# A change to a kernel

A Trainium2 kernel in Tile. Each change is traced through the code before it is run; then its result is given, and at the end why.

## The inputs

From the reference program:

~~~python
D_MODEL = 1024
BATCH = 1
SEQ = 1024
DEPTH = 1
D_MIX = D_MODEL
SB_HEADS = 8
SB_HEAD_DIM = 64
D_SB = SB_HEADS * SB_HEAD_DIM
D_RG = D_MIX - D_SB
RG_BLOCKS = 8
RG_BLOCK_DIM = D_RG // RG_BLOCKS
CONV_WIDTH = 4
RG_C = 8.0
D_IN_PROJ = 3 * D_SB + 2 * D_RG
Q_BLOCK = 128
PEER_HEADS = 8
PEER_N_KEYS = 128
PEER_N_EXPERTS = PEER_N_KEYS * PEER_N_KEYS
PEER_D_KEY = 256
PEER_HALF = PEER_D_KEY // 2
PEER_TOPK = 16
TOKEN_CHUNK = 128
EPS = 1e-6
kernel_name = "hymba_stickbreak_rglru_peer"
_drawn_inputs = setup_inputs
def setup_inputs(seed: int = 0) -> dict:
    key = jax.random.key(seed)
    ks = jax.random.split(key, 24)
    f32 = jnp.float32
    def nrm(k, shape, scale):
        return jax.random.normal(k, shape, f32) * scale
    def gain(k, shape):
        return 1.0 + 0.02 * jax.random.normal(k, shape, f32)
    u_a = jax.random.uniform(ks[11], (DEPTH, D_RG), f32, 0.9, 0.999)
    a_base = u_a ** (1.0 / RG_C)
    rg_lambda = jnp.log(a_base) - jnp.log1p(-a_base)
    return {
        "x": jax.random.normal(ks[0], (BATCH, SEQ, D_MODEL), f32),
        "norm_mix": gain(ks[1], (DEPTH, D_MODEL)),
        "w_in": nrm(ks[2], (DEPTH, D_MODEL, D_IN_PROJ), D_MODEL ** -0.5),
        "q_norm": gain(ks[3], (DEPTH, SB_HEAD_DIM)),
        "k_norm": gain(ks[4], (DEPTH, SB_HEAD_DIM)),
        "conv_w": nrm(ks[5], (DEPTH, CONV_WIDTH, D_RG), CONV_WIDTH ** -0.5),
        "conv_b": nrm(ks[6], (DEPTH, D_RG), 0.01),
        "rg_w_a": nrm(ks[7], (DEPTH, RG_BLOCKS, RG_BLOCK_DIM, RG_BLOCK_DIM), RG_BLOCK_DIM ** -0.5),
        "rg_b_a": nrm(ks[8], (DEPTH, D_RG), 0.01),
        "rg_w_x": nrm(ks[9], (DEPTH, RG_BLOCKS, RG_BLOCK_DIM, RG_BLOCK_DIM), RG_BLOCK_DIM ** -0.5),
        "rg_b_x": nrm(ks[10], (DEPTH, D_RG), 0.01),
        "rg_lambda": rg_lambda,
        "out_norm_sb": gain(ks[12], (DEPTH, D_SB)),
        "out_norm_rg": gain(ks[13], (DEPTH, D_RG)),
        "w_out": nrm(ks[14], (DEPTH, D_MIX, D_MODEL), D_MIX ** -0.5),
        "norm_ffn": gain(ks[15], (DEPTH, D_MODEL)),
        "peer_w_query": nrm(ks[16], (DEPTH, D_MODEL, PEER_HEADS, PEER_D_KEY), D_MODEL ** -0.5),
        "peer_sub_keys": nrm(ks[17], (DEPTH, PEER_HEADS, 2, PEER_N_KEYS, PEER_HALF), PEER_HALF ** -0.5),
        "peer_u": nrm(ks[18], (DEPTH, PEER_N_EXPERTS, D_MODEL), D_MODEL ** -0.5),
        "peer_v": nrm(ks[19], (DEPTH, PEER_N_EXPERTS, D_MODEL), PEER_HEADS ** -0.5),
    }
def setup_inputs(seed=0):
    import zlib
    import numpy as np
    out = dict(_drawn_inputs(seed))
    spreads = {}
    factors = {'q_norm': 4.887,
     'k_norm': 5.635,
     'rg_b_a': 24.264,
     'rg_b_x': 8.0,
     'out_norm_sb': 10.563,
     'out_norm_rg': 10.247,
     'norm_ffn': 10.064}
    for name, (base, spread) in spreads.items():
        noise = np.random.default_rng([zlib.crc32(name.encode()), seed]).standard_normal(out[name].shape)
        drawn = base * np.exp(spread * noise) if base else spread * noise
        out[name] = __import__('jax').numpy.asarray(drawn.astype(out[name].dtype))
    for name, factor in factors.items():
        out[name] = (out[name] * factor).astype(out[name].dtype)
    return out
~~~

## The kernel

This version passes the check below.

~~~python
from contextlib import ExitStack
import concourse.bass as bass
import concourse.tile as tile
from concourse import mybir
from concourse._compat import with_exitstack
F32 = mybir.dt.float32
F32R = mybir.dt.float32r
BF16 = mybir.dt.bfloat16
I32 = mybir.dt.int32
U32 = mybir.dt.uint32
AF = mybir.ActivationFunctionType
OP = mybir.AluOpType
AX = mybir.AxisListType
PSUM = bass.MemoryType.PSUM
P = 128
S = 1024
D = 1024
DK = D // P
H = 8
HD = 64
EPS = 1e-6
NEG = -3.0e38
TOPK = 16
NSLOT = 128
NT = S // P
V_GMIX, V_QG, V_KG, V_CW, V_CB, V_BA, V_BX, V_LAM = 0, 8, 9, 10, 26, 30, 34, 38
N_VEC = 42
@with_exitstack
def layer(ctx, tc, x, w_in, w_out, w_q, vecs, rows, rga, rgx, skT, eu, ev, out,
          groups=((0, 1), (2, 3), (4, 5), (6, 7)), dbg=None):
    nc = tc.nc
    dbg = dbg or {}
    cp = ctx.enter_context(tc.tile_pool(name="consts", bufs=1))
    keep = ctx.enter_context(tc.tile_pool(name="keep", bufs=1))
    vec = cp.tile([P, N_VEC], F32, name="vec")
    nc.sync.dma_start(vec, vecs)
    ffn_row = cp.tile([P, D], F32, name="ffn_row")
    nc.sync.dma_start(ffn_row, rows[0:1, 0:D].to_broadcast([P, D]))
    sb_row = cp.tile([P, 512], F32, name="sb_row")
    nc.sync.dma_start(sb_row, rows[0:1, D:D + 512].to_broadcast([P, 512]))
    rg_g = cp.tile([P, 4], F32, name="rg_g")
    nc.sync.dma_start(rg_g, rows[0, D + 512:D + 1024].rearrange("(k p) -> p k", p=P))
    wab = []
    for nm, src in (("wa", rga), ("wx", rgx)):
        w = cp.tile([P, 4, P], F32, name=nm)
        nc.vector.memset(w, 0.0)
        for s in range(2):
            nc.sync.dma_start(w[s * 64:(s + 1) * 64, :, s * 64:(s + 1) * 64], src[s * 64:(s + 1) * 64])
        wab.append(w)
    ji = cp.tile([P, P], I32, name="ji")
    nc.gpsimd.iota(ji, pattern=[[1, P]], base=0, channel_multiplier=-1)
    ident = cp.tile([P, P], F32, name="ident")
    nc.vector.tensor_scalar(ident, ji, 0.0, None, op0=OP.is_equal)
    ident_b = cp.tile([P, P], BF16, name="ident_b")
    nc.vector.tensor_scalar(ident_b, ji, 0.0, None, op0=OP.is_equal)
    cmask = cp.tile([P, P], BF16, name="cmask")
    nc.vector.tensor_scalar(cmask, ji, 0.0, -1.0e30, op0=OP.is_ge, op1=OP.mult)
    ones = cp.tile([P, P], F32, name="ones")
    nc.vector.memset(ones, 1.0)
    zero = cp.tile([P, 1], F32, name="zero")
    nc.vector.memset(zero, 0.0)
    eps = cp.tile([P, 1], F32, name="eps")
    nc.vector.memset(eps, EPS)
    i16 = cp.tile([P, 16], BF16, name="i16")
    ii16 = cp.tile([P, 16], I32, name="ii16")
    nc.gpsimd.iota(ii16, pattern=[[1, 16]], base=0, channel_multiplier=0)
    nc.vector.tensor_copy(i16, ii16)
    qkg = cp.tile([P, 2], F32, name="qkg")
    nc.vector.tensor_scalar(qkg[:, 0:1], vec[:, V_QG:V_QG + 1], 0.125, None, op0=OP.mult)
    nc.vector.tensor_copy(qkg[:, 1:2], vec[:, V_KG:V_KG + 1])
    lam = vec[:, V_LAM:V_LAM + 4]
    sp = cp.tile([P, 4, 4], F32, name="sp")
    nc.scalar.activation(sp[:, 0], lam, AF.Abs)
    nc.scalar.activation(sp[:, 1], sp[:, 0], AF.Exp, scale=-1.0)
    nc.scalar.activation(sp[:, 2], sp[:, 1], AF.Ln, bias=ones[:, 0:1])
    nc.vector.tensor_scalar(sp[:, 3], lam, -1.0, 0.0, op0=OP.mult, op1=OP.max)
    cs = cp.tile([P, 2, 4], F32, name="cs")
    nc.vector.tensor_tensor(cs[:, 1], sp[:, 2], sp[:, 3], op=OP.add)
    nc.vector.tensor_scalar(cs[:, 0], cs[:, 1], -8.0, None, op0=OP.mult)
    nc.vector.tensor_scalar(cs[:, 1], cs[:, 1], 8.0, None, op0=OP.mult)
    kT = keep.tile([P, 4, S], F32, name="kT")
    vt = keep.tile([P, NT, 512], F32, name="vt")
    xr_tail = keep.tile([P, 4, 3], F32, name="xr_tail")
    nc.vector.memset(xr_tail, 0.0)
    hs_tail = keep.tile([P, 4, 1], F32, name="hs_tail")
    nc.vector.memset(hs_tail, 0.0)
    ps = ctx.enter_context(tc.tile_pool(name="ps", bufs=1, space=PSUM))
    gat = ctx.enter_context(tc.tile_pool(name="gat", bufs=1))
    wp = ExitStack()
    stream = wp.enter_context(tc.tile_pool(name="stream", bufs=1))
    wk = wp.enter_context(tc.tile_pool(name="wk", bufs=1))
    dr = ctx.enter_context(tc.tile_pool(name="dr", bufs=1, space=bass.MemoryType.DRAM))
    x1d = [dr.tile([P, D], F32, name=f"x1d{i}") for i in range(NT)]
    h2d = [dr.tile([P, D], F32, name=f"h2d{i}") for i in range(NT)]
    def bank(name, tag="mm", bufs=4):
        return ps.tile([P, 512], F32, tag=tag, name=name, bufs=bufs)
    def big(name, cols=D, dtype=F32):
        return wk.tile([P, cols], dtype, tag="A", name=name, bufs=8)
    def half(name, cols=512):
        return wk.tile([P, cols], F32, tag="B", name=name, bufs=8)
    def split(hi, lo, src):
        nc.scalar.activation(hi, src, AF.Copy)
        nc.vector.tensor_tensor(lo, src, hi.bitcast(F32), op=OP.subtract)
    def stream_w(w, c0, nc_, k0, nk, name):
        raw = stream.tile([P, nk, nc_], F32, tag="wraw", name=name + "r", bufs=2)
        nc.sync.dma_start(raw, w[k0 * P:(k0 + nk) * P, c0:c0 + nc_].rearrange("(k p) n -> p k n", p=P))
        hi = stream.tile([P, nk, nc_], F32R, tag="whi", name=name + "h", bufs=3)
        lo = stream.tile([P, nk, nc_], F32R, tag="wlo", name=name + "l", bufs=3)
        split(hi, lo, raw)
        return hi, lo
    def rstd_of(ss, n):
        nc.scalar.activation(ss, ss, AF.Sqrt, scale=1.0 / n, bias=eps[:ss.shape[0], 0:1])
        nc.vector.reciprocal(ss, ss)
    def mm3(dst, a, b, first=True, last=True):
        n = len(a)
        i = 0
        for u, v in ((1, 0), (0, 1), (0, 0)):
            for k in range(n):
                nc.tensor.matmul(dst, a[k][u], b[k][v], start=first and i == 0, stop=last and i == 3 * n - 1)
                i += 1
    def tokens_mm(act, tiles_n, w, c0, name):
        acc = [bank(name) for _ in range(tiles_n)]
        for q in range(2):
            wh, wl = stream_w(w, c0, 256, 4 * q, 4, name)
            wr = [(wh[:, k, :], wl[:, k, :]) for k in range(4)]
            for i in range(tiles_n):
                al = [(act[0][:, 4 * q + k, i * P:(i + 1) * P], act[1][:, 4 * q + k, i * P:(i + 1) * P]) for k in range(4)]
                mm3(acc[i][:, :256], al, wr, first=q == 0, last=q == 1)
        return acc
    def chans_mm(act, T, w, c0, name):
        wh, wl = stream_w(w, c0, P, 0, DK, name)
        dst = bank(name)
        mm3(dst[:, :T], [(wh[:, k, :], wl[:, k, :]) for k in range(DK)],
            [(act[0][:, k, :], act[1][:, k, :]) for k in range(DK)])
        return dst
    def norm_T(xt, row, act, t, k0, nk, h):
        n = nk * P
        ss = wk.tile([P, 1], F32, tag="ss", name="ss", bufs=6)
        sq = big("sq")
        nc.scalar.activation(sq[:, :n], xt, AF.Square, accum_out=ss)
        rstd_of(ss, n)
        nc.vector.scalar_tensor_tensor(h, xt, ss, row, op0=OP.mult, op1=OP.mult)
        for c in range(nk // 4):
            pt = ps.tile([P, 4, P], F32, tag="tp", name="pt", bufs=2)
            for k in range(4):
                nc.tensor.transpose(pt[:, k, :], h[:, (4 * c + k) * P:(4 * c + k + 1) * P], ident)
            d = slice(k0 + 4 * c, k0 + 4 * c + 4)
            split(act[0][:, d, t * P:(t + 1) * P], act[1][:, d, t * P:(t + 1) * P], pt)
    topk_out = {}
    def group(g, tiles):
        n = len(tiles)
        T = n * P
        t0 = tiles[0] * P
        gp = ExitStack()
        gw = gp.enter_context(tc.tile_pool(name=f"gw{g}", bufs=1))
        act = [gw.tile([P, DK, T], F32R, name=f"act{i}") for i in range(2)]
        org = gw.tile([P, 4, T], F32, name="org")
        qT = gw.tile([P, 4, T], F32, name="qT")
        mix_row = big("mix_row")
        nc.sync.dma_start(mix_row, rows[0:1, 2 * D:3 * D].to_broadcast([P, D]))
        for i, tl in enumerate(tiles):
            xt = big("xt")
            nc.sync.dma_start(xt, x[tl * P:(tl + 1) * P, :])
            norm_T(xt, mix_row, act, i, 0, 8, big("hrow"))
        for c in (2, 3, 0, 1, 4, 5):
            isv, isk, cc = c >= 4, c // 2 == 1, c % 2
            acc = tokens_mm(act, n, w_in, c * 256, "pq")
            if isv:
                for i, tl in enumerate(tiles):
                    nc.scalar.activation(vt[:, tl, cc * 256:(cc + 1) * 256], acc[i][:, :256], AF.Copy)
                continue
            st = wk.tile([P, n * 4], F32, tag="qkst", name="qkst", bufs=2)
            raw = big("qkraw").rearrange("p (a c) -> p a c", c=256)
            for i in range(n):
                sq = half("qksq")
                nc.scalar.activation(sq[:, :256], acc[i][:, :256], AF.Square)
                nc.scalar.activation(raw[:, i, :], acc[i][:, :256], AF.Copy)
                nc.vector.tensor_reduce(st[:, 4 * i:4 * i + 4], sq[:, :256].rearrange("p (h d) -> p h d", d=HD), axis=AX.X, op=OP.add)
            rstd_of(st, HD)
            rv = raw[:, :n, :].rearrange("p a (h d) -> p (a h) d", d=HD)
            nc.vector.tensor_tensor(rv, rv, st[:, :, None].to_broadcast([P, n * 4, HD]), op=OP.mult)
            dst, off = (kT, t0) if isk else (qT, 0)
            for i in range(n):
                pt = ps.tile([P, 4, P], F32, tag="tp", name="pt", bufs=2)
                for k in range(2):
                    nc.tensor.transpose(pt[:, k, :], raw[:, i, k * P:(k + 1) * P], ident)
                nc.scalar.activation(dst[:, 2 * cc:2 * cc + 2, off + i * P:off + (i + 1) * P], pt[:, 0:2, :], AF.Copy,
                                     scale=qkg[:, int(isk):int(isk) + 1])
        for e in range(4):
            px = chans_mm(act, T, w_in, 1536 + e * P, "px")
            xrg = wk.tile([P, 3 + T], F32, tag="xrg", name="xrg", bufs=2)
            nc.vector.tensor_copy(xrg[:, 0:3], xr_tail[:, e, :])
            nc.scalar.activation(xrg[:, 3:], px[:, :T], AF.Copy)
            nc.vector.tensor_copy(xr_tail[:, e, :], xrg[:, T:T + 3])
            pg = chans_mm(act, T, w_in, 2048 + e * P, "pg")
            gg = half("gg")
            nc.scalar.activation(gg[:, :T], pg[:, :T], AF.Gelu_apprx_tanh)
            xc = half("xc")[:, :T]
            nc.vector.tensor_scalar(xc, xrg[:, 0:T], vec[:, V_CW + 4 * e:V_CW + 4 * e + 1], vec[:, V_CB + e:V_CB + e + 1],
                                    op0=OP.mult, op1=OP.add)
            for j in range(1, 4):
                nc.vector.scalar_tensor_tensor(xc, xrg[:, j:j + T], vec[:, V_CW + 4 * e + j:V_CW + 4 * e + j + 1], xc,
                                               op0=OP.mult, op1=OP.add)
            gates = []
            for wgt, vb, nm in ((wab[0], V_BA, "r"), (wab[1], V_BX, "i")):
                pa = bank("pa")
                nc.tensor.matmul(pa[:, :T], wgt[:, e, :], xc, start=True, stop=True)
                gt = half("gate" + nm)[:, :T]
                nc.scalar.activation(gt, pa[:, :T], AF.Sigmoid, bias=vec[:, vb + e:vb + e + 1])
                gates.append(gt)
            r, ig = gates
            th = half("th")[:, :T]
            nc.scalar.activation(th, r, AF.Tanh, scale=cs[:, 1, e:e + 1])
            a = half("a")[:, :T]
            nc.scalar.activation(a, r, AF.Exp, scale=cs[:, 0, e:e + 1])
            nc.scalar.activation(r, a, AF.Square)
            nc.vector.scalar_tensor_tensor(th, r, 1.0, th, op0=OP.add, op1=OP.mult)
            nc.scalar.activation(th, th, AF.Sqrt)
            nc.vector.tensor_tensor(ig, ig, xc, op=OP.mult)
            nc.vector.tensor_tensor(ig, ig, th, op=OP.mult)
            nc.vector.tensor_tensor_scan(xc, a, ig, hs_tail[:, e, :], op0=OP.mult, op1=OP.add)
            nc.vector.tensor_copy(hs_tail[:, e, :], xc[:, T - 1:T])
            nc.vector.tensor_tensor(org[:, e, :], xc, gg[:, :T], op=OP.mult)
        for i, tl in enumerate(tiles):
            N = (tl + 1) * P
            osb = half("osb")
            for h in range(H):
                pr, pp = h // 2, slice((h % 2) * HD, (h % 2) * HD + HD)
                be, om, pc = big("be"), big("om"), big("pc")
                for c0 in range(0, N, 512):
                    w = min(512, N - c0)
                    z = bank("z")
                    diag = c0 + w == N
                    nc.tensor.matmul(z[:, :w], qT[pp, pr, i * P:(i + 1) * P], kT[pp, pr, c0:c0 + w], start=True, stop=not diag)
                    if diag:
                        nc.tensor.matmul(z[:, w - P:w], ident_b, cmask, start=False, stop=True)
                    nc.scalar.activation(be[:, c0:c0 + w], z[:, :w], AF.Sigmoid)
                    nc.scalar.activation(om[:, c0:c0 + w], z[:, :w], AF.Sigmoid, scale=-1.0)
                nc.vector.memset(pc[:, N - 1:N], 1.0)
                nc.vector.tensor_tensor_scan(pc[:, N - 2::-1], om[:, N - 1:0:-1], zero.to_broadcast([P, N - 1]), 1.0,
                                             op0=OP.mult, op1=OP.add)
                nc.vector.tensor_tensor(be[:, :N], be[:, :N], pc[:, :N], op=OP.mult)
                wT = big("wT").rearrange("p (j q) -> p j q", q=P)
                for j0 in range(0, tl + 1, 4):
                    m = min(4, tl + 1 - j0)
                    pt = ps.tile([P, 4, P], F32, tag="tp", name="pt", bufs=2)
                    for j in range(m):
                        nc.tensor.transpose(pt[:, j, :], be[:, (j0 + j) * P:(j0 + j + 1) * P], ident)
                    nc.scalar.activation(wT[:, j0:j0 + m, :], pt[:, :m, :], AF.Copy)
                po = bank("po", "po", 2)
                for j in range(tl + 1):
                    nc.tensor.matmul(po[:, :HD], wT[:, j, :], vt[:, j, h * HD:(h + 1) * HD], start=j == 0, stop=j == tl)
                nc.scalar.activation(osb[:, h * HD:(h + 1) * HD], po[:, :HD], AF.Copy)
            norm_T(osb, sb_row, act, i, 0, 4, osb)
        pn = bank("pn")
        for e in range(4):
            sq = half("rsq")[:, :T]
            nc.scalar.activation(sq, org[:, e, :], AF.Square)
            nc.tensor.matmul(pn[:, :T], ones, sq, start=e == 0, stop=e == 3)
        rr = half("rr")[:, :T]
        nc.scalar.activation(rr, pn[:, :T], AF.Sqrt, scale=1.0 / 512, bias=eps[:, 0:1])
        nc.vector.reciprocal(rr, rr)
        for e in range(4):
            nc.vector.scalar_tensor_tensor(org[:, e, :], org[:, e, :], rg_g[:, e:e + 1], rr, op0=OP.mult, op1=OP.mult)
            split(act[0][:, 4 + e, :], act[1][:, 4 + e, :], org[:, e, :])
        x1 = []
        for i, tl in enumerate(tiles):
            t = big("x1")
            nc.sync.dma_start(t, x[tl * P:(tl + 1) * P, :])
            x1.append(t)
        for c in range(4):
            acc = tokens_mm(act, n, w_out, c * 256, "pm")
            for i in range(n):
                d = x1[i][:, c * 256:(c + 1) * 256]
                nc.vector.tensor_tensor(d, acc[i][:, :256], d, op=OP.add)
        for i, tl in enumerate(tiles):
            nc.sync.dma_start(x1d[tl], x1[i])
            h2 = big("h2")
            norm_T(x1[i], ffn_row, act, i, 0, 8, h2)
            nc.sync.dma_start(h2d[tl], h2)
        tv = [wk.tile([P, 16, 16], F32, tag="tv", name="tv", bufs=n) for _ in range(n)]
        ti = [wk.tile([P, 16, 16], U32, tag="ti", name="ti", bufs=n) for _ in range(n)]
        for hp in range(16):
            pq = chans_mm(act, T, w_q, hp * P, "pqq")
            qq = half("qq")
            nc.scalar.activation(qq[:, :T], pq[:, :T], AF.Copy)
            skh = wk.tile([P, P], F32, tag="skh", name="skh", bufs=2)
            nc.sync.dma_start(skh, skT[:, hp, :])
            sc = bank("sc")
            for i in range(n):
                nc.tensor.matmul(sc[:, i * P:(i + 1) * P], qq[:, i * P:(i + 1) * P], skh, start=True, stop=True)
            ssb = half("ssb")
            nc.scalar.activation(ssb[:, :T], sc[:, :T], AF.Copy)
            for i in range(n):
                sx = ssb[:, i * P:(i + 1) * P]
                for r in range(2):
                    v8 = tv[i][:, hp, 8 * r:8 * r + 8]
                    nc.vector.max(v8, sx)
                    nc.vector.max_index(ti[i][:, hp, 8 * r:8 * r + 8], v8, sx)
                    if r == 0:
                        nc.vector.match_replace(sx, v8, sx, NEG)
        for i, tl in enumerate(tiles):
            ca = big("cand")[:, :640].rearrange("p (h a b) -> p h a b", h=8, a=10)
            nc.vector.memset(ca, NEG)
            s1, s2 = tv[i][:, 0::2, :], tv[i][:, 1::2, :]
            def outer(dst, a0, na, nb):
                sh = [P, 8, na, nb]
                if na == 1:
                    nc.vector.tensor_tensor(dst, s1[:, :, a0:a0 + 1].to_broadcast([P, 8, nb]), s2[:, :, 0:nb], op=OP.add)
                elif nb == 1:
                    nc.vector.tensor_tensor(dst, s1[:, :, a0:a0 + na], s2[:, :, 0:1].to_broadcast([P, 8, na]), op=OP.add)
                else:
                    nc.vector.tensor_tensor(dst, s1[:, :, a0:a0 + na, None].to_broadcast(sh), s2[:, :, None, 0:nb].to_broadcast(sh), op=OP.add)
            outer(ca[:, :, 0:2, :].rearrange("p h a b -> p h (a b)"), 0, 1, 16)
            outer(ca[:, :, 2, :], 1, 1, 8)
            outer(ca[:, :, 3, 0:5], 2, 1, 5)
            outer(ca[:, :, 4, 0:4], 3, 1, 4)
            outer(ca[:, :, 5, 0:3], 4, 1, 3)
            outer(ca[:, :, 6:9, 0:2], 5, 3, 2)
            outer(ca[:, :, 9, :], 8, 8, 1)
            bv = wk.tile([P, 8, 16], F32, tag="bv", name="bv", bufs=2)
            bi = wk.tile([P, 8, 16], U32, tag="bi", name="bi", bufs=2)
            for h in range(8):
                cx = ca[:, h].rearrange("p a b -> p (a b)")
                for r in range(2):
                    v8 = bv[:, h, 8 * r:8 * r + 8]
                    nc.vector.max(v8, cx)
                    nc.vector.max_index(bi[:, h, 8 * r:8 * r + 8], v8, cx)
                    if r == 0:
                        nc.vector.match_replace(cx, v8, cx, NEG)
            ri = wk.tile([P, 2, 8, 16], I32, tag="ri", name="ri", bufs=1)
            bii = bi.bitcast(I32)
            nc.vector.tensor_scalar(ri[:, 0], bii, 3, None, op0=OP.logical_shift_right)
            nc.vector.tensor_scalar(ri[:, 1], bii, 7, None, op0=OP.bitwise_and)
            fr = big("fr").rearrange("p (s h k) -> p s h k", s=8, h=8)
            nc.vector.tensor_scalar(fr[:, 0], ri[:, 0], -1.0, 0.0, op0=OP.add, op1=OP.max)
            nc.vector.scalar_tensor_tensor(fr[:, 1], ri[:, 0], 9.0, ri[:, 1], op0=OP.is_equal, op1=OP.mult)
            nc.vector.tensor_scalar(fr[:, 2], ri[:, 0], 1.0, 8.0, op0=OP.is_equal, op1=OP.mult)
            nc.vector.tensor_tensor(fr[:, 3], ri[:, 1], fr[:, 1], op=OP.subtract)
            ab = wk.tile([P, 2, 8, 16], BF16, tag="ab", name="ab", bufs=1)
            nc.vector.tensor_tensor(ab[:, 0], fr[:, 0], fr[:, 1], op=OP.add)
            nc.vector.tensor_tensor(ab[:, 1], fr[:, 2], fr[:, 3], op=OP.add)
            tb = wk.tile([P, 8, 2, 16], BF16, tag="tb", name="tb", bufs=1)
            nc.vector.tensor_copy(tb, ti[i].rearrange("p (h s) k -> p h s k", s=2))
            ij = wk.tile([P, 2, 8, 16], F32, tag="ij", name="ij", bufs=1)
            for s in range(2):
                oh = big("oh", 2048, BF16).rearrange("p (h a b) -> p h a b", h=8, a=16)
                sh = [P, 8, 16, 16]
                nc.vector.tensor_tensor(oh.rearrange("p h a b -> p (h a) b"), ab[:, s].rearrange("p h k -> p (h k)")[:, :, None].to_broadcast([P, 128, 16]),
                                        i16[:, None, :].to_broadcast([P, 128, 16]), op=OP.is_equal)
                nc.vector.tensor_tensor(oh, oh, tb[:, :, s, None, :].to_broadcast(sh), op=OP.mult)
                nc.vector.tensor_reduce(ij[:, s].rearrange("p h k -> p (h k)"), oh.rearrange("p h a b -> p (h a) b"), axis=AX.X, op=OP.add)
            idx = gat.tile([P, NSLOT], I32, tag="idx", name="idx", bufs=NT)
            nc.vector.scalar_tensor_tensor(idx, ij[:, 0].rearrange("p h k -> p (h k)"), 128.0, ij[:, 1].rearrange("p h k -> p (h k)"),
                                           op0=OP.mult, op1=OP.add)
            gtl = gat.tile([P, 8, 16], F32, tag="g", name="g", bufs=NT)
            nc.vector.tensor_tensor(gtl, bv, bv[:, :, 0:1].to_broadcast([P, 8, 16]), op=OP.subtract)
            nc.scalar.activation(gtl, gtl, AF.Exp)
            gs = wk.tile([P, 8], F32, tag="gs", name="gs", bufs=2)
            nc.vector.tensor_reduce(gs, gtl, axis=AX.X, op=OP.add)
            nc.vector.reciprocal(gs, gs)
            nc.vector.tensor_tensor(gtl, gtl, gs[:, :, None].to_broadcast([P, 8, 16]), op=OP.mult)
            topk_out[tl] = (idx, gtl)
            if "x1" in dbg:
                nc.sync.dma_start(dbg["x1"][tl * P:(tl + 1) * P, :], x1[i])
                nc.sync.dma_start(dbg["idx"][tl * P:(tl + 1) * P, :], idx)
                nc.sync.dma_start(dbg["g"][tl * P:(tl + 1) * P, :], gtl.rearrange("p h k -> p (h k)"))
        gp.close()
    NB = 16
    def gather_tile(tl, pool, nbuf):
        idx, gtl = topk_out[tl]
        gf = gtl.rearrange("p h k -> p (h k)")
        y = pool.tile([P, D], F32, tag="y", name="y", bufs=1)
        nc.sync.dma_start(y, x1d[tl])
        h2 = pool.tile([P, D], F32, tag="h2", name="h2", bufs=1)
        nc.sync.dma_start(h2, h2d[tl])
        for b in range(NSLOT // NB):
            sl = slice(b * NB, (b + 1) * NB)
            dots = gat.tile([P, NB], F32, tag="dots", name="dots", bufs=3)
            for s in range(b * NB, (b + 1) * NB):
                u = pool.tile([P, D], F32, tag="u", name="u", bufs=nbuf)
                nc.gpsimd.indirect_dma_start(out=u, out_offset=None, in_=eu, in_offset=bass.IndirectOffsetOnAxis(ap=idx[:, s:s + 1], axis=0))
                nc.vector.scalar_tensor_tensor(u, u, 1.0, h2, op0=OP.mult, op1=OP.mult, accum_out=dots[:, s - b * NB:s - b * NB + 1])
            nc.scalar.activation(dots, dots, AF.Gelu_apprx_tanh)
            nc.vector.tensor_tensor(dots, dots, gf[:, sl], op=OP.mult)
            for s in range(b * NB, (b + 1) * NB):
                v = pool.tile([P, D], F32, tag="v", name="v", bufs=nbuf)
                nc.gpsimd.indirect_dma_start(out=v, out_offset=None, in_=ev, in_offset=bass.IndirectOffsetOnAxis(ap=idx[:, s:s + 1], axis=0))
                nc.vector.scalar_tensor_tensor(y, v, dots[:, s - b * NB:s - b * NB + 1], y, op0=OP.mult, op1=OP.add)
        nc.sync.dma_start(out[tl * P:(tl + 1) * P, :], y)
    gat1 = wp.enter_context(tc.tile_pool(name="gat1", bufs=1))
    for g, tiles in enumerate(groups):
        group(g, tiles)
        if g < len(groups) - 1 and not dbg:
            gather_tile(g, gat1, 2)
    wp.close()
    if not dbg:
        gat2 = ctx.enter_context(tc.tile_pool(name="gat2", bufs=1))
        for tl in range(len(groups) - 1, NT):
            gather_tile(tl, gat2, 6)
_OUTS = [((1, 1024, 1024), 'float32')]
def layouts(inputs):
    import numpy as np
    a = {k: np.asarray(v) for k, v in inputs.items()}
    def ch(v):
        return np.reshape(v, (-1, P)).T
    cw = a["conv_w"][0].reshape(4, 4, P).transpose(2, 1, 0).reshape(P, 16)
    vecs = np.concatenate([
        ch(a["norm_mix"][0]), np.tile(a["q_norm"][0], 2)[:, None], np.tile(a["k_norm"][0], 2)[:, None], cw,
        ch(a["conv_b"][0]), ch(a["rg_b_a"][0]), ch(a["rg_b_x"][0]), ch(a["rg_lambda"][0])], axis=1)
    rows = np.concatenate([a["norm_ffn"][0], a["out_norm_sb"][0], a["out_norm_rg"][0], a["norm_mix"][0]])[None]
    def blocks(w):
        return w.reshape(4, 2, 64, 64).transpose(1, 2, 0, 3).reshape(P, 4, 64)
    return {
        "x": a["x"][0], "w_in": a["w_in"][0], "w_out": a["w_out"][0], "w_q": a["peer_w_query"][0].reshape(D, 2048),
        "vecs": vecs, "rows": rows, "rga": blocks(a["rg_w_a"][0]), "rgx": blocks(a["rg_w_x"][0]),
        "skT": a["peer_sub_keys"][0].reshape(16, P, P).transpose(2, 0, 1),
        "eu": a["peer_u"][0], "ev": a["peer_v"][0],
    }
def kernel(**inputs):
    import numpy as np
    import concourse.bacc as _bacc
    from concourse.bass_utils import run_bass_kernel_spmd as _run
    nc = _bacc.Bacc("TRN2", target_bir_lowering=False, num_devices=1)
    arrays, args = {}, {}
    for name, v in layouts(inputs).items():
        v = np.ascontiguousarray(v)
        arrays[f"in_{name}_dram"] = v
        args[name] = nc.dram_tensor(f"in_{name}_dram", v.shape, mybir.dt.from_np(v.dtype), kind="ExternalInput").ap()
    o = nc.dram_tensor("out_0_dram", (S, D), F32, kind="ExternalOutput").ap()
    with tile.TileContext(nc) as tc:
        layer(tc, **args, out=o)
    r = _run(nc, [arrays], core_ids=[0])
    return r.results[0]["out_0_dram"].reshape(_OUTS[0][0])
~~~

## The check

Each version is built for the chip and then run in the instruction-level simulator with its race detector on. The run must end, and the outputs must be finite and agree with the reference within bounds. A version can fail by a data race, a semaphore race, a deadlock, NaN or inf, wrong values, a read of memory that it has not written, or a refusal by the build. The simulator fills memory that was never written with NaN and refuses most reads of bytes that still belong to an earlier tile. Tile gives a tile its slot at its first write; tiles of one tag take their slots in the order in which the code first writes them, while other ready work may be reordered; a deadlock over slots is found when the kernel is built.

## Change 1, to the kernel above

~~~diff
--- before.py
+++ after.py
@@ -23,19 +23,26 @@
 TOPK = 16
 NSLOT = 128
 NT = S // P
+NA = 6
+NBUF = 6
+NDT = 4
+TB = 32
+GE = 4
 V_GMIX, V_QG, V_KG, V_CW, V_CB, V_BA, V_BX, V_LAM = 0, 8, 9, 10, 26, 30, 34, 38
 N_VEC = 42
 @with_exitstack
-def layer(ctx, tc, x, w_in, w_out, w_q, vecs, rows, rga, rgx, skT, eu, ev, out,
-          groups=((0, 1), (2, 3), (4, 5), (6, 7)), dbg=None):
+def layer(ctx, tc, x, w_in, w_out, w_q, vecs, rows, rga, rgx, skT, eu, ev, euT, out,
+          groups=((0, 1, 2, 3), (4, 5, 6, 7)), dbg=None):
     nc = tc.nc
     dbg = dbg or {}
-    cp = ctx.enter_context(tc.tile_pool(name="consts", bufs=1))
-    keep = ctx.enter_context(tc.tile_pool(name="keep", bufs=1))
+    cp = ctx.enter_context(tc.tile_pool(name="consts", bufs=1, side="left"))
+    gat = ctx.enter_context(tc.tile_pool(name="gat", bufs=1, side="left"))
+    actp = ctx.enter_context(tc.tile_pool(name="actp", bufs=1, side="left"))
+    wp = ExitStack()
+    pp = ExitStack()
+    keep = wp.enter_context(tc.tile_pool(name="keep", bufs=1, side="right"))
     vec = cp.tile([P, N_VEC], F32, name="vec")
     nc.sync.dma_start(vec, vecs)
-    ffn_row = cp.tile([P, D], F32, name="ffn_row")
-    nc.sync.dma_start(ffn_row, rows[0:1, 0:D].to_broadcast([P, D]))
     sb_row = cp.tile([P, 512], F32, name="sb_row")
     nc.sync.dma_start(sb_row, rows[0:1, D:D + 512].to_broadcast([P, 512]))
     rg_g = cp.tile([P, 4], F32, name="rg_g")
@@ -65,6 +72,10 @@
     ii16 = cp.tile([P, 16], I32, name="ii16")
     nc.gpsimd.iota(ii16, pattern=[[1, 16]], base=0, channel_multiplier=0)
     nc.vector.tensor_copy(i16, ii16)
+    iof = cp.tile([P, P], F32, name="iof")
+    ioi = cp.tile([P, P], I32, name="ioi")
+    nc.gpsimd.iota(ioi, pattern=[[1, P]], base=0, channel_multiplier=0)
+    nc.vector.tensor_copy(iof, ioi)
     qkg = cp.tile([P, 2], F32, name="qkg")
     nc.vector.tensor_scalar(qkg[:, 0:1], vec[:, V_QG:V_QG + 1], 0.125, None, op0=OP.mult)
     nc.vector.tensor_copy(qkg[:, 1:2], vec[:, V_KG:V_KG + 1])
@@ -84,28 +95,28 @@
     nc.vector.memset(xr_tail, 0.0)
     hs_tail = keep.tile([P, 4, 1], F32, name="hs_tail")
     nc.vector.memset(hs_tail, 0.0)
-    ps = ctx.enter_context(tc.tile_pool(name="ps", bufs=1, space=PSUM))
-    gat = ctx.enter_context(tc.tile_pool(name="gat", bufs=1))
-    wp = ExitStack()
-    stream = wp.enter_context(tc.tile_pool(name="stream", bufs=1))
-    wk = wp.enter_context(tc.tile_pool(name="wk", bufs=1))
+    ps = pp.enter_context(tc.tile_pool(name="ps", bufs=1, space=PSUM))
+    gw = wp.enter_context(tc.tile_pool(name="gw", bufs=1, side="right"))
+    wk = wp.enter_context(tc.tile_pool(name="wk", bufs=1, side="right"))
+    sp_ = ExitStack()
+    stream = sp_.enter_context(tc.tile_pool(name="stream", bufs=1, side="right"))
     dr = ctx.enter_context(tc.tile_pool(name="dr", bufs=1, space=bass.MemoryType.DRAM))
     x1d = [dr.tile([P, D], F32, name=f"x1d{i}") for i in range(NT)]
     h2d = [dr.tile([P, D], F32, name=f"h2d{i}") for i in range(NT)]
     def bank(name, tag="mm", bufs=4):
         return ps.tile([P, 512], F32, tag=tag, name=name, bufs=bufs)
     def big(name, cols=D, dtype=F32):
-        return wk.tile([P, cols], dtype, tag="A", name=name, bufs=8)
+        return wk.tile([P, cols], dtype, tag="A", name=name, bufs=NA)
     def half(name, cols=512):
-        return wk.tile([P, cols], F32, tag="B", name=name, bufs=8)
+        return wk.tile([P, cols], F32, tag="B", name=name, bufs=NBUF)
     def split(hi, lo, src):
         nc.scalar.activation(hi, src, AF.Copy)
         nc.vector.tensor_tensor(lo, src, hi.bitcast(F32), op=OP.subtract)
     def stream_w(w, c0, nc_, k0, nk, name):
         raw = stream.tile([P, nk, nc_], F32, tag="wraw", name=name + "r", bufs=2)
         nc.sync.dma_start(raw, w[k0 * P:(k0 + nk) * P, c0:c0 + nc_].rearrange("(k p) n -> p k n", p=P))
-        hi = stream.tile([P, nk, nc_], F32R, tag="whi", name=name + "h", bufs=3)
-        lo = stream.tile([P, nk, nc_], F32R, tag="wlo", name=name + "l", bufs=3)
+        hi = stream.tile([P, nk, nc_], F32R, tag="whi", name=name + "h", bufs=2)
+        lo = stream.tile([P, nk, nc_], F32R, tag="wlo", name=name + "l", bufs=2)
         split(hi, lo, raw)
         return hi, lo
     def rstd_of(ss, n):
@@ -151,9 +162,7 @@
         n = len(tiles)
         T = n * P
         t0 = tiles[0] * P
-        gp = ExitStack()
-        gw = gp.enter_context(tc.tile_pool(name=f"gw{g}", bufs=1))
-        act = [gw.tile([P, DK, T], F32R, name=f"act{i}") for i in range(2)]
+        act = [actp.tile([P, DK, T], F32R, tag=f"act{i}", name=f"act{i}") for i in range(2)]
         org = gw.tile([P, 4, T], F32, name="org")
         qT = gw.tile([P, 4, T], F32, name="qT")
         mix_row = big("mix_row")
@@ -273,6 +282,8 @@
             for i in range(n):
                 d = x1[i][:, c * 256:(c + 1) * 256]
                 nc.vector.tensor_tensor(d, acc[i][:, :256], d, op=OP.add)
+        ffn_row = big("ffn_row")
+        nc.sync.dma_start(ffn_row, rows[0:1, 0:D].to_broadcast([P, D]))
         for i, tl in enumerate(tiles):
             nc.sync.dma_start(x1d[tl], x1[i])
             h2 = big("h2")
@@ -342,7 +353,7 @@
             nc.vector.tensor_tensor(ab[:, 1], fr[:, 2], fr[:, 3], op=OP.add)
             tb = wk.tile([P, 8, 2, 16], BF16, tag="tb", name="tb", bufs=1)
             nc.vector.tensor_copy(tb, ti[i].rearrange("p (h s) k -> p h s k", s=2))
-            ij = wk.tile([P, 2, 8, 16], F32, tag="ij", name="ij", bufs=1)
+            ij = gat.tile([P, 2, 8, 16], F32, tag="ij", name="ij", bufs=n)
             for s in range(2):
                 oh = big("oh", 2048, BF16).rearrange("p (h a b) -> p h a b", h=8, a=16)
                 sh = [P, 8, 16, 16]
@@ -360,15 +371,15 @@
             nc.vector.tensor_reduce(gs, gtl, axis=AX.X, op=OP.add)
             nc.vector.reciprocal(gs, gs)
             nc.vector.tensor_tensor(gtl, gtl, gs[:, :, None].to_broadcast([P, 8, 16]), op=OP.mult)
-            topk_out[tl] = (idx, gtl)
+            topk_out[tl] = (idx, gtl, ij)
             if "x1" in dbg:
                 nc.sync.dma_start(dbg["x1"][tl * P:(tl + 1) * P, :], x1[i])
                 nc.sync.dma_start(dbg["idx"][tl * P:(tl + 1) * P, :], idx)
                 nc.sync.dma_start(dbg["g"][tl * P:(tl + 1) * P, :], gtl.rearrange("p h k -> p (h k)"))
-        gp.close()
+        return act
     NB = 16
     def gather_tile(tl, pool, nbuf):
-        idx, gtl = topk_out[tl]
+        idx, gtl, _ = topk_out[tl]
         gf = gtl.rearrange("p h k -> p (h k)")
         y = pool.tile([P, D], F32, tag="y", name="y", bufs=1)
         nc.sync.dma_start(y, x1d[tl])
@@ -388,16 +399,105 @@
                 nc.gpsimd.indirect_dma_start(out=v, out_offset=None, in_=ev, in_offset=bass.IndirectOffsetOnAxis(ap=idx[:, s:s + 1], axis=0))
                 nc.vector.scalar_tensor_tensor(y, v, dots[:, s - b * NB:s - b * NB + 1], y, op0=OP.mult, op1=OP.add)
         nc.sync.dma_start(out[tl * P:(tl + 1) * P, :], y)
-    gat1 = wp.enter_context(tc.tile_pool(name="gat1", bufs=1))
+    dense = groups[-1]
+    ND = len(dense) * P
+    NBLK = ND // TB
+    gd = [dr.tile([P, P, TB], F32, name=f"gd{b}") for b in range(NBLK)]
+    def gates(i, tl, gp):
+        idx, gtl, ij = topk_out[tl]
+        tr = gp.tile([P, 3, P], F32, tag="tr", name="tr", bufs=2)
+        pt = ps.tile([P, 4, P], F32, tag="tp", name="pt", bufs=2)
+        for k, src in enumerate((ij[:, 0], ij[:, 1], gtl)):
+            nc.tensor.transpose(pt[:, k, :], src.rearrange("p h k -> p (h k)"), ident)
+        nc.scalar.activation(tr, pt[:, 0:3, :], AF.Copy)
+        for b in range(P // TB):
+            gs = gp.tile([P, P, TB], F32, tag="gs", name="gs", bufs=2)
+            for t4 in range(0, TB, 4):
+                pg = bank("pgt")
+                for t in range(4):
+                    tk = b * TB + t4 + t
+                    oa = gp.tile([P, P], F32, tag="oa", name="oa", bufs=4)
+                    ob = gp.tile([P, P], F32, tag="ob", name="ob", bufs=4)
+                    nc.vector.tensor_scalar(oa, iof, tr[:, 0, tk:tk + 1], tr[:, 2, tk:tk + 1], op0=OP.is_equal, op1=OP.mult)
+                    nc.vector.tensor_scalar(ob, iof, tr[:, 1, tk:tk + 1], None, op0=OP.is_equal)
+                    nc.tensor.matmul(pg[:, t * P:(t + 1) * P], ob, oa, start=True, stop=True)
+                nc.scalar.activation(gs[:, :, t4:t4 + 4].rearrange("p i t -> p t i"), pg.rearrange("p (t i) -> p t i", t=4), AF.Copy)
+            nc.sync.dma_start(gd[i * (P // TB) + b], gs)
+    def dense_experts(act):
+        dp = ctx.enter_context(tc.tile_pool(name="dp", bufs=1, side="right"))
+        pd = ctx.enter_context(tc.tile_pool(name="pd", bufs=1, space=PSUM))
+        hk = [(act[0][:, k, :], act[1][:, k, :]) for k in range(DK)]
+        nt = len(dense)
+        quads = [(t, d) for d in range(2) for t in range(nt)]
+        held, rot = quads[:6], quads[6:]
+        acc = {q: pd.tile([P, 512], F32, name=f"acc{q[0]}_{q[1]}") for q in held}
+        yr = {q: dp.tile([P, 512], F32, name=f"yr{q[0]}_{q[1]}") for q in rot}
+        wts, vs = {}, {}
+        def vprod(dst, e, q, first, last):
+            t, d = q
+            wl = tuple(x[:, t * P:(t + 1) * P] for x in wts[e])
+            vl = tuple(x[:, d * 512:(d + 1) * 512] for x in vs[e])
+            mm3(dst, [wl], [vl], first=first, last=last)
+        for e in range(P):
+            if e % GE == 0:
+                gt = dp.tile([P, NBLK, GE, TB], F32, tag="gt", name="gt", bufs=2)
+                for b in range(NBLK):
+                    nc.sync.dma_start(gt[:, b], gd[b][:, e:e + GE, :])
+            ur = dp.tile([P, DK, P], F32, tag="ur", name="ur", bufs=2)
+            nc.sync.dma_start(ur, euT[e])
+            uh = dp.tile([P, DK, P], F32R, tag="uh", name="uh", bufs=2)
+            ul = dp.tile([P, DK, P], F32R, tag="ul", name="ul", bufs=2)
+            split(uh, ul, ur)
+            vr = dp.tile([P, D], F32, tag="vr", name="vr", bufs=2)
+            nc.sync.dma_start(vr, ev[e * P:(e + 1) * P, :])
+            vh = dp.tile([P, D], F32R, tag="vh", name="vh", bufs=GE + 1)
+            vl = dp.tile([P, D], F32R, tag="vl", name="vl", bufs=GE + 1)
+            split(vh, vl, vr)
+            vs[e] = (vh, vl)
+            sp = pd.tile([P, 512], F32, tag="s", name="s")
+            mm3(sp[:, :ND], [(uh[:, k, :], ul[:, k, :]) for k in range(DK)], hk)
+            ga = dp.tile([P, ND], F32, tag="ga", name="ga", bufs=2)
+            nc.scalar.activation(ga, sp[:, :ND], AF.Gelu_apprx_tanh)
+            nc.vector.tensor_tensor(ga.rearrange("p (b t) -> p b t", t=TB), ga.rearrange("p (b t) -> p b t", t=TB), gt[:, :, e % GE, :], op=OP.mult)
+            wh = dp.tile([P, ND], F32R, tag="wh", name="wh", bufs=GE + 1)
+            wl = dp.tile([P, ND], F32R, tag="wl", name="wl", bufs=GE + 1)
+            split(wh, wl, ga)
+            wts[e] = (wh, wl)
+            for q in held:
+                vprod(acc[q], e, q, e == 0, e == P - 1)
+            if e % GE == GE - 1:
+                for q in rot:
+                    pr = pd.tile([P, 512], F32, tag="rot", name="rot")
+                    for f in range(e - GE + 1, e + 1):
+                        vprod(pr, f, q, f == e - GE + 1, f == e)
+                    if e == GE - 1:
+                        nc.vector.tensor_copy(yr[q], pr)
+                    else:
+                        nc.vector.tensor_tensor(yr[q], yr[q], pr, op=OP.add)
+        for t, d in quads:
+            xo = dp.tile([P, 512], F32, tag="ga", name="xo", bufs=2)
+            tl = dense[t]
+            nc.sync.dma_start(xo, x1d[tl][:, d * 512:(d + 1) * 512])
+            nc.vector.tensor_tensor(xo, xo, acc[t, d] if (t, d) in acc else yr[t, d], op=OP.add)
+            nc.sync.dma_start(out[tl * P:(tl + 1) * P, d * 512:(d + 1) * 512], xo)
     for g, tiles in enumerate(groups):
-        group(g, tiles)
-        if g < len(groups) - 1 and not dbg:
-            gather_tile(g, gat1, 2)
+        act = group(g, tiles)
+    if dbg:
+        sp_.close()
+        wp.close()
+        pp.close()
+        return
+    sp_.close()
+    gp = wp.enter_context(tc.tile_pool(name="gp", bufs=1, side="right"))
+    for i, tl in enumerate(dense):
+        gates(i, tl, gp)
     wp.close()
-    if not dbg:
-        gat2 = ctx.enter_context(tc.tile_pool(name="gat2", bufs=1))
-        for tl in range(len(groups) - 1, NT):
-            gather_tile(tl, gat2, 6)
+    pp.close()
+    gat2 = ctx.enter_context(tc.tile_pool(name="gat2", bufs=1, side="right"))
+    dense_experts(act)
+    for tiles in groups[:-1]:
+        for tl in tiles:
+            gather_tile(tl, gat if tl == 0 else gat2, 2 if tl == 0 else 5)
 _OUTS = [((1, 1024, 1024), 'float32')]
 def layouts(inputs):
     import numpy as np
@@ -416,6 +516,7 @@
         "vecs": vecs, "rows": rows, "rga": blocks(a["rg_w_a"][0]), "rgx": blocks(a["rg_w_x"][0]),
         "skT": a["peer_sub_keys"][0].reshape(16, P, P).transpose(2, 0, 1),
         "eu": a["peer_u"][0], "ev": a["peer_v"][0],
+        "euT": a["peer_u"][0].reshape(P, P, DK, P).transpose(0, 3, 2, 1),
     }
 def kernel(**inputs):
     import numpy as np
~~~

### Trace

1. The diff, hunk by hunk.
   - Constants: NA=6 and NBUF=6 for tags A and B, TB=32, GE=4. `layer` gains `euT`; groups become two of four tiles.
   - Pools: left `consts`, `gat`, `actp`; right `keep`, `gw`, `wk`, `stream`. PSUM moves to `pp`.
   - `ffn_row` moves from consts to tag A; `iof`, `ioi` are new.
   - `whi`/`wlo` drop from 3 to 2 slots. `act` moves to `actp` with tags; `ij` moves to `gat`, bufs=n.
   - `gates` builds one-hot matmuls into DRAM `gd`. `dense_experts` runs every expert on tiles 4..7.
   - Tail: pools close, `gat2` opens, tiles 0..3 are gathered. `layouts` adds `euT`.

2. Group shapes. n=4, T=512. `half` has 512 columns, `bank` 512 fp32 = 2 KiB, one bank. `chans_mm` with dst[:, :512] fits. `raw = big("qkraw")` viewed `(a c)`, c=256, has a=4, so n=4 fits exactly. `sc[:, i*P:(i+1)*P]` for i<4 fits one bank; the four start=True groups use disjoint columns, each closed by one matmul, so clearing bits loses nothing. `st` is [P,16].

3. PSUM count. `mm` 4, `po` 2, `tp` 2: eight banks. `tokens_mm` with n=4 holds four `mm` accumulators at once, the whole tag. The next call's first write waits for the evacuation of the first accumulator, which needs only ScalarE or VectorE. In the qk path acc[i] is read by Square and Copy into `raw` before transposes into `tp`. No cycle there. In `dense_experts`, held 6 banks, `s` 1, `rot` 1: eight, after `pp.close()`.

4. Tag A with six slots, held tiles. In the norm phase: `mix_row` held for four tiles; per tile `xt`, `hrow`, `sq`. Order of first writes: mix_row, xt, sq, hrow. Tile 2's `sq` is the eighth and takes any released slot; released ones suffice. Attention: be, om, pc, wT; at most four per head, all released in time. At the end: x1 four tiles (4 slots), then `ffn_row` (5), then per tile `h2` and `sq`. `h2 = big("h2")` and `sq` in `norm_T`: sq is written first, slot 6; then rstd, then `h2` is written by scalar_tensor_tensor. That needs a seventh slot unless one is free. Is `sq` released? Its only accessor is the Square that writes it; after that it is released, so `h2` takes its slot. For tile 1, `sq` waits for `h2`'s readers: transposes and the DMA to h2d, all free to run. x1[0] is also released after its norm when dbg is empty. No cycle closes here.
   During `tokens_mm(w_out)`, x1 uses four slots and nothing else of tag A. `xt`→`cand`, `fr`, `oh`: one at a time. Closed.

5. Tag B with six slots in the RG loop. First writes per e: gg, xc, gate r, gate i, th, a. That is exactly six, all held up to the scan. gg is held until org; xc until org. The next e's gg waits for this e's release; r frees after its last read in the sqrt chain, which needs no new B tile. The `osb` tile in attention holds one, `rsq` and `rr` little. In the peer loop qq and ssb: two. Fits.

6. `wk` tags with bufs=n: `tv`, `ti` n=4 each, 1 KiB apiece. `ij` in `gat`, bufs=4: group 0's tiles are replaced by group 1's; group 0's `ij` has its last read at `idx`, and `gates` uses only tiles 4..7. Order is fine. `act` tag slots: group 1's act is first written after group 0's last `chans_mm`. `gw` tiles `org`, `qT` have default names as tags, re-created by group 1, bufs=1; released after group 0's last reads.

7. Does the code keep names right? `sp` in `dense_experts` is local; `gates` local in `group` is a list there, and the later function is in `layer` scope. `group` assigns `gates = []`, so it is local. `pp`: `group` assigns `pr, pp = ...`, local to group. `bank` uses `ps`, still open when `gates` runs. `gs` tag lives in separate pools. `slice` target `gt` fine. Closed.

8. SBUF in bytes per partition. consts: vec 168, sb_row 2048, rg_g 16, wa and wx 4096, ji 512, ident 512, ident_b 256, cmask 256, ones 512, iof and ioi 1024, small ones about 400: near 9.8 KB, some padding. gat: idx 8×512=4096, g 8×512=4096, ij 4×1024=4096, dots 3×64; plus from `gather_tile(0, gat, 2)`: y 4096, h2 4096, u 8192, v 8192 = 24576. gat total ≈ 37.1 KB. actp: 2×8×512×4=32768. Left ≈ 79.7 KB.
   Right: keep: kT 16384, vt 16384, tails 64. gw: 16384. wk: A 6×4096=24576; B 6×2048=12288; ss, qkst small; xrg 2×2060; skh 1024; tv 4096, ti 4096; bv, bi 2048; ri 1024; ab 512; tb 512; gs 64: about 54.6 KB. stream: wraw 2×4096, whi 8192, wlo 8192 = 24576. Right ≈ 128.4 KB. Sum ≈ 208.1 KB (thousands), against about 208 KiB.

9. This lies within 5 KiB, so bytes. consts: 168+2048+16+4096+512+512+256+256+512+4+4+32(i16)+64(ii16)+512+512+8(qkg)+64(sp)+32(cs)=9608. gat: 12288+192+24576=37056. actp 32768. Left 79432. keep: 32768+48+16=32832. gw: org 8192+qT 8192=16384. wk: 24576+12288+ss 24+qkst 128+xrg 4120+skh 1024+8192+bv 1024+bi 1024+ri 1024+ab 512+tb 512+gs 64=54512. stream 24576. Right 128304. Sum 207736, about 5,100 below the limit of about 208 KiB. Padding to 32-byte units adds roughly: ss 6×28, small tiles about 25×20, xrg 40: under 1 KB. It fits.
   After `sp_.close()`, gp: tr 2×1536=3072, gs 2×16384=32768, oa 2048, ob 2048: 39936 replaces 24576, 15360 more: 223096 bytes. That exceeds about 208 KiB if all left bytes are live.

10. Are all left bytes reserved then? `gat` tags y, h2, u, v are first requested in the last loop, but a pool's size covers all its tags if it is laid out once; the pools are stacked by side, and `gat` sits beneath `actp`, so it cannot grow after `actp` is placed. With the 24576 counted, the peak is 223096 bytes, 217.9 KiB. The physical partition is 224 KiB = 229376, of which the Trainium skill's SBUF page gives about 208 KiB usable after the 16 KiB descriptor scratch. Whether that carveout applies in full to this build is what the sum turns on: the page says it is the SWDGE ring, and the kernel uses indirect DMA on GpSimd.

11. Cross-check against the passing kernel: consts 8584+4096 (ffn_row)=12680; keep 32832; gat 8192+192=8384; stream 2×4096+6×4096=32768; wk A 32768, B 16384, ss 24, qkst 64, xrg 2072, skh 1024, tv/ti 4096, bv/bi 2048, ri 1024, ab/tb 1024, ij 1024, gs 64=61616; gat1 y, h2, 2u, 2v 24576; gw act 16384+org 4096+qT 4096=24576. Total 197432. It stays below about 208 KiB and so does not contradict the limit.

12. Remaining places. dp: gt 2×8192, since NBLK 16×4×32×4=8192; ur 8192, uh 8192, ul 8192, vr 8192, vh and vl 5×4096 each=40960, ga 4096, wh and wl 5×2048 each=20480, yr 4096: 118784. gat2: y, h2 8192 plus 5×8192=40960: 49152. Left 79432+118784+49152=247368, far above even 229376.

13. Does `gat2` coexist with `dp`? `gat2` enters `ctx` before `dense_experts`, and `dp` enters `ctx` too; both stay open to the end. `gather_tile(1..3, gat2, 5)` requests its tags in that time. Recheck: left without the `gat` gather tags is 54856, and 54856+167936=222792, still above about 208 KiB. So both layouts exceed 208 KiB, by different readings of `gat`.

14. Other semantics. `gates`: oa[s,i]=(i==row)·g, ob[s,j]=(j==col); the product gives [j,i], row e=i of `gd` read as gd[b][:, e:e+GE, :]. `euT` [e, p, k, j] matches uh. `held` accumulates across e in its own bank, start at e==0 only. Values hold.

15. Forecast: the schedule and values close, but the phase sums reach 217.9 KiB with `gp` and above 217 KiB with `dp` and `gat2` under any reading, against about 208 KiB usable. The build is expected to refuse for space.

Verdict before the run: the build refuses it (chance of passing: 35 in 100).

### Result

The version was refused by the build.

~~~text
ValueError: Not enough space for pool "gp" with 39 kb per partition, max_allocated=0 in MemoryType.SB. There was 28.625 kb per partition left
  Pool allocated at kernel.py:491
  line 533, in kernel: layer(tc, **args, out=o)
~~~

## Trying a fix

Steps 9 and 10 found it: `gp` needs 39 KiB, 28.625 KiB remain, because `gather_tile(0, gat, 2)` adds 24 KiB to `gat`. Step 13's `dp` plus `gat2` overflow follows behind it. Taking tile 0 from `gat2` and cutting its `nbuf` to 3 supplies both phases.

~~~diff
--- before.py
+++ after.py
@@ -498,5 +498,5 @@
     for tiles in groups[:-1]:
         for tl in tiles:
-            gather_tile(tl, gat if tl == 0 else gat2, 2 if tl == 0 else 5)
+            gather_tile(tl, gat2, 3)
 _OUTS = [((1, 1024, 1024), 'float32')]
 def layouts(inputs):
~~~

`gp` then finds 28.625 + 24 = 52.625 KiB for its 39. Later, left 54856, `dp` 118784 and `gat2` 32768 bytes make 206408, about 6.3 KiB below the limit of about 208 KiB before padding. Three slots each for `u` and `v` suffice, since each row is consumed by one instruction. The remaining risk is a slot deadlock or a wrong value in the dense phase that the refusal hid. Chance of passing: 77 in 100.

The patched version passed the check.

The run confirms that `gp` fits and that no later pool is refused; the patched version was not run on a chip. The patch cures the fault. It gives up tile 0's own slots in `gat`, so that gather must wait for the space of `gat2`, and two of the five `u` and `v` slots for tiles 1 to 3. The two halves of the edited line were run only together, so step 13's second overflow was never shown by a message of its own.

## Why change 1 failed

The rule, from the message together with the Trainium skill's SBUF page, is that a pool must fit beside all pools still open, within about 208 KiB per partition. A pool counts all its tags, those first requested later included. Before the change the gather buffers lay in `gat1`, which `wp.close()` freed before `gat2` opened, and step 11's total stayed under the limit.

On a chip. The build refuses this version, so no program exists and nothing reaches a chip.

The trace in hindsight. Step 9 decided it, with the sum that includes `gp`. Step 4 is false in "Tile 2's `sq` is the eighth": after `mix_row` and three tiles for each of tiles 0 and 1, `xt` is eighth and `sq` ninth. Step 5 is false in "all held up to the scan": `r` is last read when `th` is formed and `th` by the multiply into `ig`, both before it.

The result settles step 10's doubts: `gat` reserves its late tags, and the 208 KiB limit applies. Steps 12 and 13 named a second overflow, `dp` with `gat2`, which the build did not reach in the failing version. The patched version lacks it: `dp` stays at 118784 bytes, `gat2` shrinks to 32768 and the left side to 54856.

To carry over. When a change adds a pool late or splits pools over two sides, sum every pool still open at that moment, with tags first requested much later counted in full, and see which stack each close empties.
